# Expert FFN slice widths, and the per-expert scatter split into two token halves

A Trainium2 kernel in Tile, reviewed for correctness before it was run.

## The reference

~~~python
import math
import jax, jax.numpy as jnp
from jax import lax
import numpy as np
D_MODEL = 1024
BATCH = 1
SEQ = 256
DEPTH = 2
HEAD_DIM = 64
NA_HEADS = 8
NA_WIDTH = NA_HEADS * HEAD_DIM
GRID_W = 64
NA_KH_MAX = 8
NA_KW = 16
NA_QCOLS = 16
NA_KCOLS = NA_QCOLS + NA_KW
SW_HEADS = 8
SW_KV_HEADS = 2
SW_GROUP = SW_HEADS // SW_KV_HEADS
SW_WIDTH = SW_HEADS * HEAD_DIM
SW_KV_WIDTH = SW_KV_HEADS * HEAD_DIM
SW_WINDOW = 128
SW_BLOCK = 128
ROT_DIM = HEAD_DIM // 4
ROPE_THETA = 500000.0
OFF_QNA = NA_WIDTH
OFF_KNA = 2 * NA_WIDTH
OFF_VNA = 3 * NA_WIDTH
OFF_QSW = OFF_VNA + SW_WIDTH
OFF_KSW = OFF_QSW + SW_KV_WIDTH
OFF_VSW = OFF_KSW + SW_KV_WIDTH
N_BRANCHES = 2
PROJ_COLS = OFF_VSW + N_BRANCHES * D_MODEL
D_FF_DENSE = 2816
N_EXPERTS = 8
TOP_K = 2
D_FF_EXPERT = 3584
N_DENSE_LAYERS = (DEPTH + 1) // 2
N_MOE_LAYERS = DEPTH // 2
DEEPNORM_ALPHA = (2 * DEPTH) ** 0.25
DEEPNORM_BETA = (8 * DEPTH) ** -0.25
LN_EPS = 1e-5
NEG_INF = -1e30
kernel_name = "hybrid_natten_swa_moe_deepnorm"
def layer_norm(x, g, b):
    xf = x.astype(jnp.float32)
    mu = jnp.mean(xf, axis=-1, keepdims=True)
    var = jnp.mean(jnp.square(xf - mu), axis=-1, keepdims=True)
    return ((xf - mu) * lax.rsqrt(var + LN_EPS)).astype(x.dtype) * g + b
def partial_rotary(x, pos):
    half = ROT_DIM // 2
    inv_freq = 1.0 / (ROPE_THETA ** (jnp.arange(0, ROT_DIM, 2, dtype=jnp.float32) / ROT_DIM))
    ang = pos.astype(jnp.float32)[:, None] * inv_freq[None, :]
    cos = jnp.cos(ang)[None, :, None, :]
    sin = jnp.sin(ang)[None, :, None, :]
    x1 = x[..., :half].astype(jnp.float32)
    x2 = x[..., half:ROT_DIM].astype(jnp.float32)
    rot = jnp.concatenate([x1 * cos - x2 * sin, x2 * cos + x1 * sin], axis=-1).astype(x.dtype)
    return jnp.concatenate([rot, x[..., ROT_DIM:]], axis=-1)
def neighbourhood_attention(q, k, v, rpb):
    B, S, H, D = q.shape
    rows = S // GRID_W
    kh = min(NA_KH_MAX, rows)
    n_cb = GRID_W // NA_QCOLS
    r = np.arange(rows)
    row_start = np.clip(r - kh // 2, 0, rows - kh)
    key_rows = row_start[:, None] + np.arange(kh)[None, :]
    cb_start = np.clip(np.arange(n_cb) * NA_QCOLS - NA_KW // 2, 0, GRID_W - NA_KCOLS)
    key_cols = cb_start[:, None] + np.arange(NA_KCOLS)[None, :]
    key_tok = (key_rows[:, None, :, None] * GRID_W + key_cols[None, :, None, :])
    key_tok = key_tok.reshape(rows, n_cb, kh * NA_KCOLS)
    kg = jnp.take(k, key_tok, axis=1)
    vg = jnp.take(v, key_tok, axis=1)
    qb = q.reshape(B, rows, n_cb, NA_QCOLS, H, D)
    s = jnp.einsum('brjqhd,brjkhd->brjhqk', qb, kg,
                   preferred_element_type=jnp.float32) * (D ** -0.5)
    qcol = np.arange(n_cb)[:, None] * NA_QCOLS + np.arange(NA_QCOLS)[None, :]
    qcs = np.clip(qcol - NA_KW // 2, 0, GRID_W - NA_KW)
    kcol = key_cols[:, None, :]
    valid = (kcol >= qcs[..., None]) & (kcol < qcs[..., None] + NA_KW)
    dr = key_rows - r[:, None] + (NA_KH_MAX - 1)
    dc = np.clip(kcol - qcol[..., None] + (NA_KW - 1), 0, 2 * NA_KW - 2)
    dri = dr[:, None, None, :, None]
    dci = dc[None, :, :, None, :]
    bias = rpb[:, dri, dci].astype(jnp.float32)
    mask = np.broadcast_to(valid[None, :, :, None, :], (rows, n_cb, NA_QCOLS, kh, NA_KCOLS))
    bias = jnp.where(mask[None], bias, NEG_INF)
    bias = bias.reshape(H, rows, n_cb, NA_QCOLS, kh * NA_KCOLS).transpose(1, 2, 0, 3, 4)
    p = jax.nn.softmax(s + bias[None], axis=-1)
    o = jnp.einsum('brjhqk,brjkhd->brjqhd', p.astype(v.dtype), vg)
    return o.reshape(B, S, H * D)
def sliding_window_attention(q, k, v, sink):
    B, S, HQ, D = q.shape
    nb = S // SW_BLOCK
    pad = ((0, 0), (SW_BLOCK, SW_BLOCK), (0, 0), (0, 0))
    kp = jnp.pad(k, pad).reshape(B, nb + 2, SW_BLOCK, SW_KV_HEADS, D)
    vp = jnp.pad(v, pad).reshape(B, nb + 2, SW_BLOCK, SW_KV_HEADS, D)
    kb = jnp.concatenate([kp[:, :-2], kp[:, 1:-1], kp[:, 2:]], axis=2)
    vb = jnp.concatenate([vp[:, :-2], vp[:, 1:-1], vp[:, 2:]], axis=2)
    qb = q.reshape(B, nb, SW_BLOCK, SW_KV_HEADS, SW_GROUP, D)
    s = jnp.einsum('bnqkgd,bnskd->bnkgqs', qb, kb,
                   preferred_element_type=jnp.float32) * (D ** -0.5)
    qpos = np.arange(SW_BLOCK)[:, None] + SW_BLOCK
    kpos = np.arange(3 * SW_BLOCK)[None, :]
    band = np.abs(qpos - kpos) <= SW_WINDOW
    kabs = np.arange(nb)[:, None, None] * SW_BLOCK + kpos[None] - SW_BLOCK
    valid = band[None] & (kabs >= 0) & (kabs < S)
    s = jnp.where(valid[None, :, None, None], s, NEG_INF)
    sink_logit = sink.astype(jnp.float32).reshape(SW_KV_HEADS, SW_GROUP)[None, None, :, :, None, None]
    m = jnp.maximum(jnp.max(s, axis=-1, keepdims=True), sink_logit)
    p = jnp.exp(s - m)
    denom = jnp.sum(p, axis=-1, keepdims=True) + jnp.exp(sink_logit - m)
    o = jnp.einsum('bnkgqs,bnskd->bnqkgd', (p / denom).astype(v.dtype), vb)
    return o.reshape(B, S, HQ * D)
def mixer_block(x, w_in, b_gate, rpb, sink, w_branch_na, w_branch_sw, w_out):
    B, S, _ = x.shape
    proj = x @ w_in
    q_na, k_na, v_na, q_sw, k_sw, v_sw, gate_logits = jnp.split(
        proj, [OFF_QNA, OFF_KNA, OFF_VNA, OFF_QSW, OFF_KSW, OFF_VSW], axis=-1)
    hs = lambda t, h: t.reshape(B, S, h, HEAD_DIM)
    y_na = neighbourhood_attention(hs(q_na, NA_HEADS), hs(k_na, NA_HEADS), hs(v_na, NA_HEADS), rpb)
    pos = jnp.arange(S, dtype=jnp.int32)
    qs = partial_rotary(hs(q_sw, SW_HEADS), pos)
    ks = partial_rotary(hs(k_sw, SW_KV_HEADS), pos)
    y_sw = sliding_window_attention(qs, ks, hs(v_sw, SW_KV_HEADS), sink)
    y_na = y_na @ w_branch_na
    y_sw = y_sw @ w_branch_sw
    gates = jax.nn.sigmoid((gate_logits + b_gate).astype(jnp.float32)).astype(x.dtype)
    g_na, g_sw = jnp.split(gates, N_BRANCHES, axis=-1)
    return (g_na * y_na + g_sw * y_sw) @ w_out
def swiglu(x, w_gate, w_up, w_down):
    return (jax.nn.silu(x @ w_gate) * (x @ w_up)) @ w_down
def moe_swiglu(x, w_router, w_gate, w_up, w_down):
    B, S, D = x.shape
    xt = x.reshape(B * S, D)
    logits = (xt @ w_router).astype(jnp.float32)
    top_vals, top_idx = lax.top_k(logits, TOP_K)
    top_w = jax.nn.softmax(top_vals, axis=-1)
    combine = jnp.sum(jax.nn.one_hot(top_idx, N_EXPERTS, dtype=jnp.float32) * top_w[..., None], axis=1)
    combine = combine.astype(x.dtype)
    y = jnp.zeros_like(xt)
    for e in range(N_EXPERTS):
        y = y + combine[:, e:e + 1] * swiglu(xt, w_gate[e], w_up[e], w_down[e])
    return y.reshape(B, S, D)
def setup_inputs(seed: int = 0) -> dict:
    key = jax.random.key(seed)
    ks = jax.random.split(key, 24)
    f32 = jnp.float32
    nrm = lambda k, shape, scale: jax.random.normal(k, shape, f32) * scale
    beta = DEEPNORM_BETA
    col_scale = np.ones((PROJ_COLS,), np.float32)
    col_scale[OFF_KNA:OFF_VNA] = beta
    col_scale[OFF_KSW:OFF_VSW] = beta
    w_in = nrm(ks[1], (DEPTH, D_MODEL, PROJ_COLS), D_MODEL ** -0.5) * jnp.asarray(col_scale)
    return {
        "x": nrm(ks[0], (BATCH, SEQ, D_MODEL), 1.0),
        "emb_ln_g": 1.0 + nrm(ks[2], (D_MODEL,), 0.02),
        "emb_ln_b": nrm(ks[3], (D_MODEL,), 0.02),
        "w_in": w_in,
        "b_gate": nrm(ks[4], (DEPTH, N_BRANCHES * D_MODEL), 0.1),
        "na_rpb": nrm(ks[5], (DEPTH, NA_HEADS, 2 * NA_KH_MAX - 1, 2 * NA_KW - 1), 0.2),
        "sw_sink": nrm(ks[6], (DEPTH, SW_HEADS), 0.5),
        "w_branch_na": nrm(ks[7], (DEPTH, NA_WIDTH, D_MODEL), beta * NA_WIDTH ** -0.5),
        "w_branch_sw": nrm(ks[8], (DEPTH, SW_WIDTH, D_MODEL), beta * SW_WIDTH ** -0.5),
        "w_out": nrm(ks[9], (DEPTH, D_MODEL, D_MODEL), beta * D_MODEL ** -0.5),
        "ln1_g": 1.0 + nrm(ks[10], (DEPTH, D_MODEL), 0.02),
        "ln1_b": nrm(ks[11], (DEPTH, D_MODEL), 0.02),
        "ffn_w_gate": nrm(ks[12], (N_DENSE_LAYERS, D_MODEL, D_FF_DENSE), beta * D_MODEL ** -0.5),
        "ffn_w_up": nrm(ks[13], (N_DENSE_LAYERS, D_MODEL, D_FF_DENSE), beta * D_MODEL ** -0.5),
        "ffn_w_down": nrm(ks[14], (N_DENSE_LAYERS, D_FF_DENSE, D_MODEL), beta * D_FF_DENSE ** -0.5),
        "moe_router": nrm(ks[15], (N_MOE_LAYERS, D_MODEL, N_EXPERTS), D_MODEL ** -0.5),
        "moe_w_gate": nrm(ks[16], (N_MOE_LAYERS, N_EXPERTS, D_MODEL, D_FF_EXPERT), beta * D_MODEL ** -0.5),
        "moe_w_up": nrm(ks[17], (N_MOE_LAYERS, N_EXPERTS, D_MODEL, D_FF_EXPERT), beta * D_MODEL ** -0.5),
        "moe_w_down": nrm(ks[18], (N_MOE_LAYERS, N_EXPERTS, D_FF_EXPERT, D_MODEL), beta * D_FF_EXPERT ** -0.5),
        "ln2_g": 1.0 + nrm(ks[19], (DEPTH, D_MODEL), 0.02),
        "ln2_b": nrm(ks[20], (DEPTH, D_MODEL), 0.02),
    }
def reference(x, emb_ln_g, emb_ln_b, w_in, b_gate, na_rpb, sw_sink, w_branch_na, w_branch_sw,
              w_out, ln1_g, ln1_b, ffn_w_gate, ffn_w_up, ffn_w_down, moe_router, moe_w_gate,
              moe_w_up, moe_w_down, ln2_g, ln2_b):
    x = layer_norm(x, emb_ln_g, emb_ln_b)
    for layer in range(DEPTH):
        m = mixer_block(x, w_in[layer], b_gate[layer], na_rpb[layer], sw_sink[layer],
                        w_branch_na[layer], w_branch_sw[layer], w_out[layer])
        x = layer_norm(DEEPNORM_ALPHA * x + m, ln1_g[layer], ln1_b[layer])
        i = layer // 2
        if layer % 2 == 0:
            f = swiglu(x, ffn_w_gate[i], ffn_w_up[i], ffn_w_down[i])
        else:
            f = moe_swiglu(x, moe_router[i], moe_w_gate[i], moe_w_up[i], moe_w_down[i])
        x = layer_norm(DEEPNORM_ALPHA * x + f, ln2_g[layer], ln2_b[layer])
    return x
_drawn_inputs = setup_inputs
def setup_inputs(seed=0):
    import zlib
    import numpy as np
    out = dict(_drawn_inputs(seed))
    spreads = {}
    factors = {'emb_ln_g': 2.745,
     'emb_ln_b': 2.985,
     'b_gate': 8.0,
     'na_rpb': 8.0,
     'sw_sink': 8.0,
     'w_branch_na': 4.019,
     'w_branch_sw': 6.347,
     'w_out': 3.41}
    for name, (base, spread) in spreads.items():
        noise = np.random.default_rng([zlib.crc32(name.encode()), seed]).standard_normal(out[name].shape)
        drawn = base * np.exp(spread * noise) if base else spread * noise
        out[name] = __import__('jax').numpy.asarray(drawn.astype(out[name].dtype))
    for name, factor in factors.items():
        out[name] = (out[name] * factor).astype(out[name].dtype)
    return out
~~~

## The kernel before

This version passed the check below.

Parts that the change does not touch are left out, as marked.

~~~python
import math
from contextlib import ExitStack
import numpy as np
import concourse.bass as bass
import concourse.tile as tile
from concourse import mybir
from concourse.bass import ds
from concourse._compat import with_exitstack
F32 = mybir.dt.float32
F32R = mybir.dt.float32r
BF16 = mybir.dt.bfloat16
I32 = mybir.dt.int32
AF = mybir.ActivationFunctionType
OP = mybir.AluOpType
AX = mybir.AxisListType
S, D, DEPTH = 256, 1024, 2
KC = D // 128
HD = 64
NH = 8
GRID_W, NA_KW = 64, 16
PROJ = 4352
FD, FE, NE = 2816, 3584, 8
ALPHA = (2 * DEPTH) ** 0.25
EPS = 1e-5
NEG = -1e30
RPB_R, RPB_C = 15, 31
TAB = 5 * RPB_C + 64
EARLY, LAST = (1, 5), 4
PE, ACT, DVE, SP = (mybir.EngineType.PE, mybir.EngineType.Activation, mybir.EngineType.DVE, mybir.EngineType.SP)
SA, SB = 64, 32
SLOTS = SA + SB
C_COS, C_SIN, C_SWM, C_NAM, C_TRI, C_IOTA, C_LOW, C_ID, C_END = np.cumsum(
# ... lines 33 to 54 left out
def tile_encoder(ctx: ExitStack, tc: tile.TileContext, x_in, emb_g, emb_b, w_in, b_gate, na_rpb, sw_sink,
# ... lines 56 to 59 left out
    cp = ctx.enter_context(tc.tile_pool(name="consts", bufs=1))
    wp = ctx.enter_context(tc.tile_pool(name="weights", bufs=4))
    xp = ctx.enter_context(tc.tile_pool(name="xres", bufs=1))
    bp = ctx.enter_context(tc.tile_pool(name="branches", bufs=1))
    rp = ctx.enter_context(tc.tile_pool(name="route", bufs=1))
    sp = ctx.enter_context(tc.tile_pool(name="small", bufs=4))
    pp = ctx.enter_context(tc.tile_pool(name="psum", bufs=4, space=bass.MemoryType.PSUM))
    def mm_bank():
        return pp.tile([128, 512], F32, tag="mm", name="mm")
    def acc_bank(i):
        return pp.tile([128, 512], F32, tag=f"a{i}", name=f"a{i}", bufs=1)
    flip = [0]
    part = [0]
    def part_tile(shape, name, step=1, dt=F32):
        k = (part[0] + 1) % 2
        part[0] += step
        return sp.tile(shape, dt, tag=f"part{k}", name=name, bufs=1)
    def tr_bank():
        flip[0] ^= 1
        return acc_bank(2 + flip[0])
# ... lines 80 to 82 left out
    xt = xp.tile([128, 2, D], F32, name="x")
# ... lines 84 to 86 left out
    pcol = cp.tile([128, 96], F32, name="pcol")
    ident = cp.tile([128, 128], F32, name="ident")
# ... lines 89 to 91 left out
    cst = cp.tile([128, C_ID - C_TRI], F32, name="cst")
# ... lines 93 to 95 left out
    sinks = cp.tile([128, DEPTH, NH], F32, name="sinks")
# ... lines 97 to 99 left out
    ones = rp.tile([128, 128], BF16, name="ones")
    pool.memset(ones, 1.0)
    def warm(n):
        ps = mm_bank().rearrange("p (a b) -> p a b", a=4)
        for _ in range(n):
            pe.matmul(ps, ones, ones[:, None, :].to_broadcast([128, 4, 128]), start=True, stop=True)
    eps = cp.tile([128, 1], F32, name="eps")
# ... lines 107 to 116 left out
    def raw_tile(room=None, dt=F32):
        turn[0] += 1
        if room is None and rooms:
            p, tag, bufs = rooms[turn[0] % len(rooms)]
            return p.tile([128, 2048], dt, tag=tag, name="raw", **bufs)
        if room:
            return extra[0].tile([128, 2048], dt, tag="xraw", name="xraw")
        return wp.tile([128, 2048], dt, tag="raw", name="raw")
    def split_tile(name):
        nth[0] += 1
        if nth[0] // 2 % 4 == 3:
            return wp.tile([128, 2048], F32R, tag=name + "4", name=name, bufs=1)
        return wp.tile([128, 2048], F32R, tag=name, name=name, bufs=3)
    def load_w(src, a, b, loads=1, splits=1):
# ... lines 131 to 134 left out
        lo = split_tile("lo")[:, :a * b].rearrange("p (a b) -> p a b", a=a)
        behind, after = hold and hold[0] <= 0, hold[1:]
        if hold:
            hold[0] -= 1
# ... lines 139 to 146 left out
        with ExitStack() as es:
            if behind and after[1]:
                es.enter_context(tc.issue_after(after[1]))
            eng = splitters.pop() if splitters else dve
            for i in range(0, a, a // splits):
                p = slice(i, i + a // splits)
# ... lines 153 to 164 left out
    def ln_stats(v):
        st = sp.tile([128, 2, 6], F32, name="bnst")
        mv = sp.tile([128, 2], F32, name="bnmv")
        rs = sp.tile([128, 1], F32, name="bnrs")
# ... lines 169 to 177 left out
    def bcast(v, eng=pool):
        g = xp.tile([128, D], F32, tag="gb", name="gb", bufs=1)
# ... lines 180 to 189 left out
    def new_xT():
        return (xp.tile([128, KC, S], F32R, tag="xTh", name="xTh"),
                xp.tile([128, KC, S], F32R, tag="xTl", name="xTl"))
    def to_xT(x, ln, t, hi, lo, full=None, mid=None):
        tk = slice(t * 128, (t + 1) * 128)
        fs = []
        for c4 in range(2):
            cs = slice(4 * c4, 4 * c4 + 4)
            ps = mm_bank().rearrange("p (c s) -> p c s", c=4)
            for i in range(4):
                c = 4 * c4 + i
# ... lines 201 to 205 left out
            for i in range(4):
# ... lines 207 to 209 left out
                else:
                    a = act.activation(f[:, i], ps[:, i], AF.Identity, bias=b, scale=g)
            fs.append((cs, f))
        if full is not None:
            return a
# ... lines 215 to 227 left out
    def mixer(l, xh, xl, rest, x, mp, close_attention, early):
        ap = open_pool("att%d" % l, 1, "right")
        win = w_in[l].rearrange("(c p) n -> p c n", p=128)
        att = ap.tile([128, C_TRI], F32, name="att")
# ... lines 232 to 237 left out
        def proj_x(ws, n, t, evict, between=None):
            ps = mm_bank()[:, :n]
            tk = slice(t * 128, (t + 1) * 128)
            with ExitStack() as es:
                for c in range(KC):
                    wh, wl = ws[c // 4]
                    if between and c == 2:
                        es.enter_context(tc.manual_schedule(engines={PE}))
                        between()
                    mm3(ps, xh[:, c, tk], xl[:, c, tk], wh[:, c % 4], wl[:, c % 4], c == 0, c == 7)
            return evict(t, ps)
        def proj_w(c0, evict):
            wh, wl = load_w(win[:, :, c0:c0 + 256], 8, 256)
            ps = mm_bank().rearrange("p (m s) -> p m s", m=2)
            for m in range(2):
                for c in range(KC):
# ... lines 254 to 256 left out
        qksw = ap.tile([128, 2, 10, HD], F32, tag="qksw", name="qksw")
        vsw = ap.tile([128, 2, 2, HD], F32, name="vsw")
        vna = ap.tile([128, 2, NH, HD], F32, name="vna")
        qkT = ap.tile([128, 2, 4, S], F32, tag="qkT", name="qkT")
        qsT = ap.tile([128, 4, S], F32, name="qsT")
        ksT = ap.tile([128, 2, S], F32, name="ksT")
        gates = [mp.tile([128, 2, S], F32, tag="gm", name="gate", bufs=8) for _ in range(8)]
# ... lines 264 to 295 left out
        rope = ap.tile([128, 3, 2, 10, 8], F32, tag="pt", name="rope", bufs=2)
# ... lines 297 to 303 left out
        kdup = ap.tile([128, 2, 2, 2, HD], F32, tag="pt", name="kdup", bufs=2)
        for i in range(2):
            dve.tensor_copy(kdup[:, :, :, i], qksw[:, :, 8:10])
        for c2 in range(3):
            ps = tr_bank().rearrange("p (c s) -> p c s", c=2)
            for i in range(2):
                for t in range(2):
# ... lines 311 to 316 left out
        def scores(qT, kT, sc, add, sink):
            pss = [mm_bank().rearrange("p (t s) -> p t s", t=2) for _ in range(2)]
            for qt in range(2):
                for i in range(2):
                    pr = slice(i * 64, (i + 1) * 64)
                    pe.matmul(pss[i][:, qt], qT[pr, qt * 128:(qt + 1) * 128], kT[pr], start=True, stop=True)
            for i in range(2):
                dve.tensor_add(sc[:, i], pss[i], sc[:, i] if add is None else add)
            nm = sp.tile([128, 4], F32, name="nm")
            sc4 = sc.rearrange("p i t s -> p (i t) s")
            den = sp.tile([128, 4], F32, name="den")
            rec = sp.tile([128, 4], F32, name="rec")
# ... lines 329 to 336 left out
            if sink is not None:
                es = sp.tile([128, 4], F32, name="es")
# ... lines 339 to 344 left out
        def attend(sc, v, yh, yl, rev=False):
            pts = []
            for i in range(2):
                ps = tr_bank().rearrange("p (k s) -> p k s", k=2)
                for kc in range(2):
                    for qt in range(2):
                        pe.transpose(ps[:, kc, qt * 128:(qt + 1) * 128], sc[:, i, qt, kc * 128:(kc + 1) * 128], ident)
                pt = ap.tile([128, 2, S], F32, tag="pt", name="pt", bufs=2)
                if rev:
                    act.activation(pt.rearrange("p k (b s) -> p (k b) s", s=64), backward(ps), AF.Copy)
                else:
                    act.activation(pt, ps, AF.Copy)
                pts.append(pt)
            def out():
                yb = y_bank()[:, :S]
                for kc in range(2):
                    for i in range(2):
                        pe.matmul(yb[i * 64:(i + 1) * 64], v(kc, i), pts[i][:, kc], start=kc == 0, stop=kc == 1)
                act.activation(yh, yb, AF.Copy)
                dve.tensor_sub(yl, yb, yh)
            return out
        sw = bp.tile([128, 2, 4, S], F32R, tag="br0", name="sw")
        na = bp.tile([128, 2, 4, S], F32R, tag="br1", name="na")
        swh, swl, nah, nal = sw[:, 0], sw[:, 1], na[:, 0], na[:, 1]
        def sw_scores(c):
            sc = ap.tile([128, 2, 2, S], F32, tag="sc", name="sc", bufs=3)
            scores(qsT[:, c], ksT[:, c // 2], sc, swm, sinks[:, l, 2 * c:2 * c + 2, None])
            return lambda: attend(sc, lambda kc, i: vsw[:, kc, c // 2], swh[:, c], swl[:, c])
        def na_table(h):
            tab = xp.tile([128, 4, TAB], F32, tag="gb", name="tab", bufs=1)
# ... lines 375 to 380 left out
        def na_bias(c, tab):
            if c:
                sc = ap.tile([128, 2, 2, S], F32, tag="sc", name="nb", bufs=3)
            else:
                sc = ap.tile([128, 2, 2, S], F32, tag="qksw", name="nb0")
# ... lines 386 to 392 left out
        def na_scores(c, sc):
            scores(qkT[:, 0, c], qkT[:, 1, c], sc, None, None)
            return lambda: attend(sc, lambda kc, i: vna[:, kc, 2 * c + i], nah[:, c], nal[:, c], True)
        def ev_qk(c):
            o = qkT[:, c // 2, 2 * (c % 2):2 * (c % 2) + 2]
            if c >= 2:
                return lambda ps: act.activation(o, ps, AF.Copy)
            return lambda ps: act.activation(o.rearrange("p k (b s) -> p (k b) s", s=64), backward(ps), AF.Copy,
                                             scale=0.125)
        def ev_gate(j):
# ... lines 403 to 412 left out
        for u in range(12):
            proj_w(u * 256 if u < 4 else 2304 + (u - 4) * 256, ev_qk(u) if u < 4 else ev_gate(u - 4))
            if out:
                out()
            scored = sw_scores(u) if u < 4 else na_scores(u - 4, nbs.pop(u - 4)) if u < 8 else None
            out = turned and turned()
            turned = scored
            if u in (3, 4):
# ... lines 421 to 425 left out
        for n in range(2):
            ws = [load_w(wb[l].rearrange("(c p) n -> p c n", p=128)[:, :, n * 512:(n + 1) * 512], 4, 512)
                  for wb in (w_bna, w_bsw)]
            for mi in range(4):
                m = n * 4 + mi
                cs = slice(mi * 128, (mi + 1) * 128)
                ps = mm_bank().rearrange("p (b s) -> p b s", b=2)
                for b, (yh, yl) in enumerate(((nah, nal), (swh, swl))):
                    wh, wl = ws[b]
# ... lines 435 to 439 left out
                mg = mp.tile([128, 2, S], F32R, tag="gm", name="merged", bufs=8)
                act.activation(mg[:, 0], tm[:, 0], AF.Copy)
                dve.tensor_sub(mg[:, 1], tm[:, 0], mg[:, 0])
                merged.append(mg)
        wo = w_out[l].rearrange("(c p) n -> p c n", p=128)
        wos = [[load_w(wo[:, kh * 4:kh * 4 + 4, n * 512:(n + 1) * 512], 4, 512) for kh in range(2)] for n in range(2)]
# ... lines 446 to 466 left out
    def open_pool(name, bufs, side):
        es = ExitStack()
        p = es.enter_context(tc.tile_pool(name=name, bufs=bufs, side=side, reuse_waits="tile"))
        pools[name] = es
        return p
    def dense_ffn(x, xh, xl, rest, fp, early):
# ... lines 473 to 476 left out
        NJ = FD // 256
        def load_gu(j):
            return [load_w(w[:, :, j * 256:(j + 1) * 256], 8, 256) for w in (wg, wu)]
        def new_h():
            return (fp.tile([128, 2, S], F32R, name="hh", bufs=4), fp.tile([128, 2, S], F32R, name="hl", bufs=4))
        def first():
# ... lines 483 to 486 left out
            for t in range(2):
                tk = slice(t * 128, (t + 1) * 128)
                ps = mm_bank().rearrange("p (b s) -> p b s", b=2)
                for b, (wh, wl) in enumerate(ws):
                    with ExitStack() as es:
# ... lines 492 to 496 left out
                h = fp.tile([128, S], F32, name="h", bufs=3)
                with tc.issue_after(out.ins):
                    act.activation(h, ps[:, 0], AF.Silu)
                dve.tensor_mul(h, h, ps[:, 1])
                hts.append(h)
            yield hh, hl
            for t, h in enumerate(hts):
                tk = slice(t * 128, (t + 1) * 128)
                ps = mm_bank().rearrange("p (m s) -> p m s", m=4)[:, 0:2]
                for m in range(2):
                    pe.transpose(ps[:, m], h[:, m * 128:(m + 1) * 128], ident)
# ... lines 508 to 510 left out
        def gate_up(j):
            ws = load_gu(j)
            hh, hl = new_h()
            for m in range(2):
                cs = slice(m * 128, (m + 1) * 128)
                ps = mm_bank().rearrange("p (b s) -> p b s", b=2)
                for b, (wh, wl) in enumerate(ws):
                    for c in range(KC):
                        mm3(ps[:, b], wh[:, c, cs], wl[:, c, cs], xh[:, c], xl[:, c], c == 0, c == 7)
                h = fp.tile([128, S], F32, name="h", bufs=3)
# ... lines 521 to 527 left out
        def down(j, t, h, d):
            tk = slice(t * 128, (t + 1) * 128)
            (hh, hl), (dh, dl) = h, d
            for n in range(2):
                ns = slice(n * 512, (n + 1) * 512)
                for m in range(2):
                    mm3(accs[2 * t + n], hh[:, m, tk], hl[:, m, tk], dh[:, m, ns], dl[:, m, ns],
                        j == 0 and m == 0, j == NJ - 1 and m == 1)
        steps = first()
        hs = [next(steps)]
        for j in range(1, NJ):
            hs.append(gate_up(j))
            if j == 1:
                next(steps)
# ... lines 542 to 546 left out
        for t in range(2):
            for j in range(NJ - LAST, NJ):
                with ExitStack() as es:
                    if t and j >= NJ - 2:
                        es.enter_context(tc.manual_schedule(engines={PE}))
                        if j == NJ - 2:
# ... lines 553 to 562 left out
    def rest(ln, g, b):
        def part():
            out = to_xT(xt, ln, 1, *xT)
            if ln == 0:
                return lambda: ln_apply(xt, bcast(g, nc.sync), b, pool)
            hold_back(0, *out)
            ln_apply(xt, bcast(g), b, pool)
# ... lines 570 to 573 left out
    with tc.manual_schedule(engines={PE, ACT, DVE}):
        warm(12)
        second = ln_stats(xt[:, 1])
        to_xT(xt, 0, 0, *nxt, mid=lambda: ln_norm(xt[:, 1], second))
        warm(6)
    xT = list(nxt)
    with tc.tile_pool(name="mix0", bufs=1) as mp:
        mixer(0, *xT, rest(0, emb_g, emb_b), xt, mp, lambda ap: pools["att0"].close(), early(1))
    xT = list(nxt)
    with tc.tile_pool(name="ffn0", bufs=1) as fp:
# ... lines 584 to 586 left out
    def prefetch_room(ap):
        pools["att1"].close()
        extra.append(open_pool("wextra", 7, "right"))
        ctx.push(pools["wextra"])
        rt["wr"] = wr = xp.tile([128, KC, 32], F32, tag="gb", name="wr", bufs=1)
        pool.memset(wr, 0.0)
        pool.dma_start(wr[:, :, 0:NE], router[0].rearrange("(c p) e -> p c e", p=128))
    trib = rp.tile([128, 128], BF16, name="trib")
    pool.tensor_copy(trib, tri)
    lg = rp.tile([128, 2, NE], F32, name="lg")
    rank = rp.tile([128, 2, NE], F32, name="rank")
    Ab = rp.tile([128, 2, NE], BF16, name="Ab")
    A = rp.tile([128, 2, NE], F32, name="A")
    pos = rp.tile([128, 2, NE], F32, name="pos")
    cnt_f = rp.tile([128, NE], F32, name="cnt_f")
    def route(t):
        tk = slice(t * 128, (t + 1) * 128)
        if not t:
            rt["xth"] = bp.tile([128, 2, D], F32R, tag="br0", name="xth")
            rt["xtl"] = bp.tile([128, 2, D], F32R, tag="br1", name="xtl")
            rt["xfull"] = xp.tile([128, KC, S], F32, tag="xTh", name="xfull")
# ... lines 608 to 612 left out
        yield
        ps = mm_bank()
        for c in range(KC):
            r = slice(32 * (c % 4), 32 * (c % 4) + 32)
# ... lines 617 to 619 left out
        yield m
        ps = mm_bank()[:, :128]
        m = pe.transpose(ps, lgT, ident)
        dve.tensor_reduce(lg[:, t], ps.rearrange("p (g e) -> p e g", g=4)[:, 0:NE], axis=AX.X, op=OP.add)
# ... lines 624 to 634 left out
        yield m
        ps = mm_bank()
        if t:
            pe.matmul(ps[:, 0:8], ones, Ab[:, 0], start=True, stop=False)
# ... lines 639 to 647 left out
    with tc.tile_pool(name="mix1", bufs=1, reuse_waits="tile") as mp:
        mixer(1, *xT, rest(2, ln2_g[0], ln2_b[0]), xt, mp, prefetch_room, routed)
    ep = ctx.enter_context(tc.tile_pool(name="moe", bufs=1, reuse_waits="tile"))
    xth, xtl = rt["xth"], rt["xtl"]
    def route_weights():
        oh = [ep.tile([128, 2, NE], F32, name=f"oh{i}") for i in range(2)]
        v = [ep.tile([128, 2], F32, name=f"v{i}") for i in range(2)]
        tmp = ep.tile([128, 2, NE], F32, name="rt_tmp")
# ... lines 656 to 659 left out
        w1 = ep.tile([128, 2], F32, name="w1")
# ... lines 661 to 666 left out
        comb = ep.tile([128, 2, NE], F32, name="comb")
# ... lines 668 to 671 left out
    FIXED = 2
    RANK_AT = [3, 0, 4, 1, 2, 5]
    WIDE = [True] * FIXED + [r < 3 for r in RANK_AT]
    def take_turns(comb):
        n, own = NE - FIXED, slice(FIXED, NE)
        who = ep.tile([128, n], I32, name="who")
        cap, left = (ep.tile([128, NE], F32, name=v) for v in ("cap", "left"))
        cmax = ep.tile([128, 1], F32, name="cmax")
        cmi = ep.tile([128, 1], I32, name="cmi")
        c = cnt_f[:, own]
        this, other = c[:, :, None].to_broadcast([128, n, n]), c[:, None, :].to_broadcast([128, n, n])
        g, q = (ep.tile([128, n, n], F32, name="turn%d" % i) for i in range(2))
# ... lines 684 to 687 left out
        rk = ep.tile([128, n], F32, name="turn_rk")
# ... lines 689 to 692 left out
        for k, v in enumerate((pos, comb)):
            o = ep.tile([128, 2, NE], F32, name="turn_v%d" % k)
            dve.tensor_copy(o[:, :, 0:FIXED], v[:, :, 0:FIXED])
            for t in range(2):
                dve.tensor_mul(q, g, v[:, t, None, own].to_broadcast([128, n, n]))
                dve.tensor_reduce(o[:, t, own], q, axis=AX.X, op=OP.add)
            res.append(o)
        dve.tensor_mul(q, g, iota[:, None, FIXED - 1:NE - 1].to_broadcast([128, n, n]))
        at = ep.tile([128, n], F32, name="turn_at")
        dve.tensor_reduce(at, q, axis=AX.X, op=OP.add)
        dve.tensor_copy(who, at)
        dve.memset(cap, float(SLOTS))
        dve.tensor_scalar(cap[:, own], rk, sum(WIDE) - FIXED - 0.5, float(SB), op0=OP.is_lt, op1=OP.mult)
        dve.tensor_scalar(cap[:, own], cap[:, own], float(SA), None, op0=OP.add)
        dve.tensor_sub(left, cnt_f, cap)
        dve.reduce_max(cmax, left, axis=AX.X)
        dve.tensor_scalar(cmi, cmax, float(SLOTS), None, op0=OP.add)
        return res[0], res[1], who, cap, cmi
    def gather(S_sel, n, bank=lambda c2: mm_bank()):
        gx = xp.tile([128, KC, 256], F32, tag="xTh", name="gx")[:, :, :n]
        pss = {}
        def token_tile(c2, t):
            if not t:
                pss[c2] = bank(c2).rearrange("p (c s) -> p c s", c=2)[:, :, :n]
            for i in range(2):
                c = 2 * c2 + i
                for k, src in enumerate((xth, xtl)):
                    pe.matmul(pss[c2][:, i], src[:, t, c * 128:(c + 1) * 128], S_sel[:, t], start=i + k + t == 0,
                              stop=i + k + t == 3)
        def out(c2):
            g, b = ln_col(3, 2 * c2)
            act.activation(gx[:, 2 * c2], pss[c2][:, 0], AF.Identity, bias=b, scale=g)
            g, b = ln_col(3, 2 * c2 + 1)
            dve.tensor_scalar(gx[:, 2 * c2 + 1], pss[c2][:, 1], g, b, op0=OP.mult, op1=OP.add)
        def step(c2):
            for t in range(2):
                token_tile(c2, t)
            out(c2)
        return gx, [lambda c2=c2: step(c2) for c2 in range(KC // 2)], (token_tile, out)
    def select(S_sel, sl, pcols, ts=(0, 1)):
        for t in ts:
            dve.tensor_scalar(S_sel[:, t, sl], iota, pcols(t), None, op0=OP.is_equal)
    SLICES = [(0, 1024), (1024, 1024), (2048, 1024), (3072, 512)]
    LASTJ = len(SLICES) - 1
    pack = {}
    def new_pack():
        pk = xp.tile([128, 256], F32, tag="gb", name="pack", bufs=1)
        pool.tensor_copy(pk[:, 0:128].rearrange("p (a s) -> p a s", a=2),
                         iota[:, None, 0:SA].to_broadcast([128, 2, SA]))
        pool.tensor_copy(pk[:, 128:256].rearrange("p (a s) -> p a s", a=4),
                         iota[:, None, SA:SLOTS].to_broadcast([128, 4, SB]))
        pack["rows"] = pk
    def expert_start(pcols, wide=True):
        S2 = part_tile([128, 2, 256], "S2")
        na = 1 + wide
        for t in range(2):
            dve.tensor_scalar(S2[:, t, 0:128 * na], pack["rows"][:, 0:128 * na], pcols(t), None, op0=OP.is_equal)
        ps = tr_bank().rearrange("p (a s) -> p a s", a=2)
        for a in range(na):
            for t in range(2):
                pe.transpose(ps[:, a, t * 128:(t + 1) * 128], S2[:, t, a * 128:(a + 1) * 128], ident)
        ST = ep.tile([128, 2, S], F32, name="ST")
        dve.tensor_copy(ST[:, 0:na], ps[:, 0:na])
        return ST
    def gate_up(wg, wu, gx, j, wide=True):
        c0, W = SLICES[j]
        nk, Q = 2048 // W, W // 4
        A, B = [], mm_bank() if wide else None
        for b, w in enumerate((wg, wu)):
            A.append(mm_bank())
            sets = [A[b][:, 0:Q], A[b][:, Q:2 * Q]] + ([B[:, b * 256:b * 256 + Q]] if wide else [])
            for kk in range(KC // nk):
                wt = load_raw(w[:, kk * nk:(kk + 1) * nk, c0:c0 + W], nk, W)
                for k in range(nk):
                    c = kk * nk + k
                    for s, out in enumerate(sets):
                        for q in range(4):
                            pe.matmul(out[q * 32:q * 32 + 32], gx[:, c, s * 32:s * 32 + 32],
                                      wt[:, k, q * Q:(q + 1) * Q], start=c == 0 and s != 1, stop=c == KC - 1 and s != 0)
        n = 3 if wide else 2
        h = part_tile([128, 512], "eh")[:, 0:2 * Q]
# ... lines 774 to 776 left out
        if wide:
            hb = ep.tile([128, 256], F32, name="hb")[:, 0:Q]
            act.activation(hb, B[:, 0:Q], AF.Silu)
            dve.tensor_mul(hb, hb, B[:, 256:256 + Q])
            parts.append((hb, 1))
        return parts
    def h_turn(parts):
        hT = ep.tile([128, 768], F32, name="hT", bufs=2)
        out = []
        at = 0
        for v, n in parts:
            N = v.shape[1]
            nb = N // n // 32
            dve.transpose(hT[:, at:at + N], v.rearrange("p (s f b) -> p s b f", s=n, f=32))
            out += [hT[:, at + i * 32 * nb:at + (i + 1) * 32 * nb].rearrange("p (b s) -> p b s", b=nb)
                    for i in range(n)]
            at += N
        return out
    def down(wd, hT, yb, j, between=(), final=False):
        between = list(between)
        c0, W = SLICES[j]
        nb = W // 128
        for m in range(nb):
            if m % 2 == 0:
                wt = load_raw(wd[:, c0:c0 + W].rearrange("e (p b) n -> p (e b) n", b=nb)[:, m:m + 2], 2, 1024,
                              1 + (final and m + 2 == nb))
            w = wt[:, m % 2]
            first, last = j == m == 0, j == LASTJ and m == nb - 1
            for n in range(2):
                for s in range(2):
                    r = n * 64 + s * 32
                    pe.matmul(yb[0][r:r + 32], hT[s][:, m], w[:, n * 512:(n + 1) * 512], start=first, stop=last)
            if len(yb) > 1:
                for n in range(2 * (m % 2)):
                    for i in range(2):
                        r = n * 64 + i * 32
                        pe.matmul(yb[1][r:r + 32], hT[2][:, m - 1 + i], wt[:, i, n * 512:(n + 1) * 512],
                                  start=j == 0 and m == 1, stop=last)
            if between and m % 2:
                between.pop(0)()
    def expert_out(yb):
        y = ep.tile([128, 2, 512], F32, name="y")
        act.activation(y[:, 0], yb[0], AF.Copy)
        if len(yb) > 1:
            dve.tensor_copy(y[:, 1], yb[1])
        return y[:, 0:len(yb)]
    def scatter(ST, y, ccols, t):
        tk = slice(t * 128, (t + 1) * 128)
        pss = [tr_bank() for _ in range(2)]
        k = y.shape[1]
        for a in range(k):
            for n in range(2):
                r = slice(n * 64, n * 64 + 64)
                pe.matmul(pss[n], ST[r, a, tk], y[r, a], start=a == 0, stop=a == k - 1)
        for n in range(2):
            ns = slice(n * 512, (n + 1) * 512)
            dve.scalar_tensor_tensor(xt[:, t, ns], pss[n], ccols(t), xt[:, t, ns], op0=OP.mult, op1=OP.add)
    def expert_end(ST, y, ccols):
        for t in range(2):
            scatter(ST, y, ccols, t)
    st = rp.tile([128, 2, 2, 6], F32, name="out_st")
    mv = rp.tile([128, 2, 2], F32, name="out_mv")
    sd = rp.tile([128, 2], F32, name="out_sd")
    nm = rp.tile([128, 1], F32, name="out_nm")
    def out_part(t):
        for n in range(2):
            dve.bn_stats(st[:, t, n], xt[:, t, n * 512:(n + 1) * 512])
    def out_stats(t):
        dve.bn_aggr(mv[:, t], st[:, t])
        act.activation(sd[:, t:t + 1], mv[:, t, 1:2], AF.Sqrt, bias=eps)
        dve.reciprocal(sd[:, t:t + 1], sd[:, t:t + 1])
        if t:
            dve.scalar_tensor_tensor(nm, mv[:, 1, 0:1], -1.0, sd[:, 1:2], op0=OP.mult, op1=OP.mult)
    mgv = moe_g[0].rearrange("e (c p) n -> p e c n", p=128)
    muv = moe_u[0].rearrange("e (c p) n -> p e c n", p=128)
    turns = []
    def pair_select(Sp, pi, ts=(0, 1)):
        for i in range(2):
            e = 2 * pi + i
            src = turns[0] if turns else pos
            select(Sp, slice(i * 128, (i + 1) * 128), lambda t: src[:, t, e:e + 1], ts)
    def pair_start(pi):
        Sp = ep.tile([128, 2, 256], F32R, name="Sp")
        pair_select(Sp, pi)
        gx, steps, _ = gather(Sp, 256)
        return Sp, gx, steps
    rooms += ([(extra[0], "xraw", {})] * 7 + [(wp, "raw", {})] * 4 + [(wp, "hi4", {"bufs": 1}), (wp, "lo4", {"bufs": 1})]
              + [(wp, "hi", {"bufs": 3}), (wp, "lo", {"bufs": 3})] * 3 + [(xp, "xTl", {})])
    turn[0] = -1
    Sp = ep.tile([128, 2, 256], F32R, name="Sp")
    gx, _, (gather_tile, gather_out) = gather(Sp, 256, acc_bank)
    with tc.manual_schedule(engines={PE}):
        steps = route(1)
        next(steps)
        next(routed)
        pair_select(Sp, 0, (0,))
        warm(4)
        next(steps)
# ... lines 875 to 880 left out
        warm(4)
        pair_select(Sp, 0, (1,))
        for c2 in range(KC // 2):
            gather_tile(c2, 1)
            gather_out(c2)
    pair = Sp, gx, None
    ln_apply(xt, bcast(ln1_g[1]), ln1_b[1], pool)
    for t in range(2):
        pool.tensor_scalar(xt[:, t], xt[:, t], ALPHA, None, op0=OP.mult)
    new_pack()
    late = None
    ends = []
    for e in range(NE):
        Sp, gx, _ = pair
        hs = slice(e % 2 * 128, e % 2 * 128 + 128)
        wide = WIDE[e]
        if e < FIXED:
            wg, wu, wd = mgv[:, e], muv[:, e], moe_d[0, e:e + 1]
        else:
            it = nc.values_load(turns[2][0:1, e - FIXED:e - FIXED + 1], engines=[SP], min_val=0, max_val=NE - 1,
                                skip_runtime_bounds_check_because="a sum with one term, the index of an expert")
            wg, wu = (w[:, ds(it, 1)].rearrange("p e c n -> p (e c) n") for w in (mgv, muv))
            wd = moe_d[0, ds(it, 1)]
        for j in range(LASTJ + 1):
            final = e == NE - 1 and j == LASTJ
            with ExitStack() as es:
                if e == j == 0:
                    es.enter_context(tc.manual_schedule(engines={PE}))
                h = gate_up(wg, wu, gx[:, :, hs], j, wide)
            hT = h_turn(h)
            if e == 0 and j == 1:
                comb = route_weights()
                turns += take_turns(comb)
            steps = []
            if j == LASTJ and e % 2 and e + 1 < NE:
                pair = pair_start(e // 2 + 1)
                steps = pair[2]
            if j == 1 and ends:
                ends.pop()()
            if final:
                act.activation(sd[:, 0:1], eps, AF.Sqrt)
            if late:
                late(steps)
            if j == 1:
                ST = expert_start(lambda t: turns[0][:, t, e:e + 1], wide)
            if j == 0:
                yb = [acc_bank(n) for n in range(1 + wide)]
            def late(between, e=e, j=j, hT=hT, wd=wd, ST=ST if j else None, yb=yb, final=final):
                ccols = lambda t: turns[1][:, t, e:e + 1]
                down(wd, hT, yb, j, between, final)
                if j == LASTJ:
                    y = expert_out(yb)
                    if not final:
                        return ends.append(lambda: expert_end(ST, y, ccols))
                    for t in range(2):
                        scatter(ST, y, ccols, t)
                        out_part(t)
                        out_stats(t)
    with tc.manual_schedule(engines={PE}):
        late(())
    gbf = raw_tile(False)
    gf, bf = gbf[:, :D], gbf[:, D:]
    pool.dma_start(gf, ln2_g[1].partition_broadcast(128))
    pool.dma_start(bf, ln2_b[1].partition_broadcast(128))
    _, _, _, cap, cmi = turns
    cnt = nc.values_load(cmi[0:1, 0:1], min_val=0, max_val=S)
    with tc.If(cnt > SLOTS):
        only_extra[0] = True
        new_pack()
        dve.tensor_scalar(cap, cap, -float(SLOTS), None, op0=OP.add)
        dve.tensor_sub(pos, pos, cap[:, None, :].to_broadcast([128, 2, NE]))
        with tc.For_i(0, -(-(S - SA) // SLOTS), 1):
            dve.tensor_scalar(pos, pos, -float(SLOTS), None, op0=OP.add)
            with tc.For_i(0, NE, 1) as e:
                pe_col = ep.tile([128, 2, 1], F32, name="pe_col")
                ce_col = ep.tile([128, 2, 1], F32, name="ce_col")
                dve.tensor_copy(pe_col, pos[:, :, ds(e, 1)])
                dve.tensor_copy(ce_col, comb[:, :, ds(e, 1)])
                Sp = ep.tile([128, 2, 256], F32R, name="Sp")
                select(Sp, slice(0, 128), lambda t: pe_col[:, t])
                gx, steps, _ = gather(Sp[:, :, 0:128], 128)
                for step in steps:
                    step()
                wg, wu = (w[:, ds(e, 1)].rearrange("p e c n -> p (e c) n") for w in (mgv, muv))
                wd = moe_d[0, ds(e, 1)]
                ST = expert_start(lambda t: pe_col[:, t])
                yb = [acc_bank(n) for n in range(2)]
                for j in range(LASTJ + 1):
                    down(wd, h_turn(gate_up(wg, wu, gx, j)), yb, j)
                expert_end(ST, expert_out(yb), lambda t: ce_col[:, t])
        for t in range(2):
            out_part(t)
            out_stats(t)
    ov = out[0].rearrange("(t p) d -> p t d", p=128)
    with tc.manual_schedule(engines={ACT, DVE}):
        for t, n in ((1, 1), (0, 0), (0, 1), (1, 0)):
            mean, rs = mv[:, t, 0:1], sd[:, t:t + 1]
            ns = slice(n * 512, (n + 1) * 512)
            v = xt[:, t, ns]
            if t and n:
                act.activation(v, v, AF.Identity, bias=nm, scale=rs)
                pool.tensor_mul(v, v, gf[:, ns])
                pool.tensor_add(v, v, bf[:, ns])
            else:
                dve.scalar_tensor_tensor(v, v, mean, gf[:, ns], op0=OP.subtract, op1=OP.mult)
                dve.scalar_tensor_tensor(v, v, rs, bf[:, ns], op0=OP.mult, op1=OP.add)
            nc.sync.dma_start(ov[:, t, ns], v)
_INS = ["x", "emb_ln_g", "emb_ln_b", "w_in", "b_gate", "na_rpb", "sw_sink", "w_branch_na", "w_branch_sw", "w_out",
        "ln1_g", "ln1_b", "ffn_w_gate", "ffn_w_up", "ffn_w_down", "moe_router", "moe_w_gate", "moe_w_up",
        "moe_w_down", "ln2_g", "ln2_b"]
_OUTS = [((1, S, D), "float32")]
def kernel(**inputs):
    import numpy as _np
    import concourse.bacc as _bacc
    import concourse.tile as _tile
    from concourse import mybir as _mybir
    from concourse.bass_utils import run_bass_kernel_spmd as _run
    nc = _bacc.Bacc("TRN2", target_bir_lowering=False, num_devices=1, dynamic_dma_scratch_size=2048)
    arrays, args = {}, []
    cols = [inputs["emb_ln_g"], inputs["emb_ln_b"]]
    for w, l in (("ln1", 0), ("ln2", 0), ("ln1", 1)):
        cols += [inputs[w + "_g"][l], inputs[w + "_b"][l]]
    cols += [v for v in inputs["b_gate"]]
    laid = {"consts": make_consts(),
            "pcol": _np.ascontiguousarray(_np.concatenate([_np.asarray(v).reshape(-1, 128) for v in cols]).T)}
    for name in _INS + ["pcol", "consts"]:
        a = laid[name] if name in laid else _np.ascontiguousarray(inputs[name])
        arrays[f"in_{name}_dram"] = a
        args.append(nc.dram_tensor(f"in_{name}_dram", a.shape, _mybir.dt.from_np(a.dtype), kind="ExternalInput").ap())
    for i, (shape, dtype) in enumerate(_OUTS):
        dt = _mybir.dt.from_np(_np.dtype(dtype))
        args.append(nc.dram_tensor(f"out_{i}_dram", shape, dt, kind="ExternalOutput").ap())
# ... lines 1013 to 1017 left out
~~~

## The change

The 3584 hidden columns of each expert are cut into 1024, 1024, 768 and 768 instead of three wide slices and one of 512, so that the tail of an expert keeps the tensor engine busier. The scatter of a finished expert becomes two entries in `ends`. One is issued before the next expert's first down projection and one after it, so that a short burst of matmuls no longer waits on the two transpose banks. The last expert's scatter takes its banks from the `mm` rotation, which is idle by then.

~~~diff
--- before.py
+++ after.py
@@ -731,9 +731,9 @@
         return gx, [lambda c2=c2: step(c2) for c2 in range(KC // 2)], (token_tile, out)
     def select(S_sel, sl, pcols, ts=(0, 1)):
         for t in ts:
             dve.tensor_scalar(S_sel[:, t, sl], iota, pcols(t), None, op0=OP.is_equal)
-    SLICES = [(0, 1024), (1024, 1024), (2048, 1024), (3072, 512)]
+    SLICES = [(0, 1024), (1024, 1024), (2048, 768), (2816, 768)]
     LASTJ = len(SLICES) - 1
     pack = {}
     def new_pack():
         pk = xp.tile([128, 256], F32, tag="gb", name="pack", bufs=1)
@@ -819,22 +819,19 @@
         act.activation(y[:, 0], yb[0], AF.Copy)
         if len(yb) > 1:
             dve.tensor_copy(y[:, 1], yb[1])
         return y[:, 0:len(yb)]
-    def scatter(ST, y, ccols, t):
+    def scatter(ST, y, ccols, t, bank=tr_bank):
         tk = slice(t * 128, (t + 1) * 128)
-        pss = [tr_bank() for _ in range(2)]
+        pss = [bank() for _ in range(2)]
         k = y.shape[1]
         for a in range(k):
             for n in range(2):
                 r = slice(n * 64, n * 64 + 64)
                 pe.matmul(pss[n], ST[r, a, tk], y[r, a], start=a == 0, stop=a == k - 1)
         for n in range(2):
             ns = slice(n * 512, (n + 1) * 512)
             dve.scalar_tensor_tensor(xt[:, t, ns], pss[n], ccols(t), xt[:, t, ns], op0=OP.mult, op1=OP.add)
-    def expert_end(ST, y, ccols):
-        for t in range(2):
-            scatter(ST, y, ccols, t)
     st = rp.tile([128, 2, 2, 6], F32, name="out_st")
     mv = rp.tile([128, 2, 2], F32, name="out_mv")
     sd = rp.tile([128, 2], F32, name="out_sd")
     nm = rp.tile([128, 1], F32, name="out_nm")
@@ -915,13 +912,15 @@
             if j == LASTJ and e % 2 and e + 1 < NE:
                 pair = pair_start(e // 2 + 1)
                 steps = pair[2]
             if j == 1 and ends:
-                ends.pop()()
+                ends.pop(0)()
             if final:
                 act.activation(sd[:, 0:1], eps, AF.Sqrt)
             if late:
                 late(steps)
+            if j == 1 and ends:
+                ends.pop(0)()
             if j == 1:
                 ST = expert_start(lambda t: turns[0][:, t, e:e + 1], wide)
             if j == 0:
                 yb = [acc_bank(n) for n in range(1 + wide)]
@@ -930,11 +929,12 @@
                 down(wd, hT, yb, j, between, final)
                 if j == LASTJ:
                     y = expert_out(yb)
                     if not final:
-                        return ends.append(lambda: expert_end(ST, y, ccols))
+                        ends.extend(lambda t=t: scatter(ST, y, ccols, t) for t in range(2))
+                        return
                     for t in range(2):
-                        scatter(ST, y, ccols, t)
+                        scatter(ST, y, ccols, t, mm_bank)
                         out_part(t)
                         out_stats(t)
     with tc.manual_schedule(engines={PE}):
         late(())
@@ -966,9 +966,11 @@
                 ST = expert_start(lambda t: pe_col[:, t])
                 yb = [acc_bank(n) for n in range(2)]
                 for j in range(LASTJ + 1):
                     down(wd, h_turn(gate_up(wg, wu, gx, j)), yb, j)
-                expert_end(ST, expert_out(yb), lambda t: ce_col[:, t])
+                y = expert_out(yb)
+                for t in range(2):
+                    scatter(ST, y, lambda t: ce_col[:, t], t)
         for t in range(2):
             out_part(t)
             out_stats(t)
     ov = out[0].rearrange("(t p) d -> p t d", p=128)
~~~

## The check

The check is the build for the chip, then a run in the instruction-level simulator with its race detector on. The run must end, and the outputs must be finite and agree with the reference within bounds. The ways it can end:

A. it passes
B. a data race: two accesses to the same memory (SBUF, PSUM or DRAM) that nothing orders, a PSUM bank conflict among them
C. a semaphore race: a wait that different increments can meet, or an increment or clear that is not ordered with a wait and can change what the wait sees
D. deadlock or hang: instructions wait on each other for ever, whether the build finds the cycle, the simulator stops, or the run times out
E. NaN or inf turns up in an output or on the way
F. wrong values: finite, but they differ from the reference by more than the check allows
G. a read of memory that was never written or still holds another tile's data, or an access out of bounds
H. the build refuses the kernel: no space, an operand or instruction that the hardware rules do not allow, or a check of the builder such as low-precision accumulation
I. the chip stops the program with an error

## The review, before the run

**Slice geometry.** The slices cover 0..3584 without a gap. For W=768, `nk, Q = 2048 // W, W // 4` gives nk=2 and Q=192, so `KC // nk` is 4 loads of 2×768=1536 elements, within a 2048-element raw tile. `load_raw` is not shown. Every earlier call filled exactly 2048, so a missing `[:, :a * b]` there would now show; `load_w` slices in that way, so this is a small risk.

**PSUM in `gate_up`.** The sets occupy columns 0:192 and 192:384 of `A[b]`, and `b*256 : b*256+192` of `B`. All stay inside one bank. `start=c == 0 and s != 1` lets set 1 rely on the bits that set 0 cleared in the same bank and quadrant, which the Trainium skill's PSUM page permits for disjoint columns. The second start in `B` comes after the first group is complete and clears only bits. Safe.

**Transpose layout.** `h_turn` gets N=384, n=2, nb=6. Partition q·32+f, block b holds column q·192+f·6+b = p·6+b, which matches `"e (p b) n -> p (e b) n"` with b=6. `hT` uses 384+192=576 of 768 columns. Safe.

**Accumulation in `down`.** nb=6 is even, so the `m % 2` pairing for `yb[1]` holds. `first` and `last` still hit the first and last matmul once each. Safe.

**Steps interleaved into `down`.** This place deserves the least trust. At `j == LASTJ` of experts 1, 3 and 5, `pair_start` returns `KC // 2` = 4 gather steps, and `late(steps)` hands them to the pending down projection. That `late` was defined in the trip j=2, so it runs `down(..., 2, between, final)`.

Steps leave the list only through `if between and m % 2: between.pop(0)()`. With the old `SLICES[2]` of 1024, nb was 8 and m=1,3,5,7 gave four pops. With 768, nb is 6 and m=1,3,5 gives three.

`between = list(between)` is a local copy, nothing drains it after the loop, and the next trip unpacks `Sp, gx, _ = pair` and discards the list. The step with c2=3 is therefore never issued for pairs 1, 2 and 3.

That step is the only writer of `gx[:, 6]` and `gx[:, 7]`. Expert 2, j=0, then reads `gx[:, c, s * 32:s * 32 + 32]` for c=6 and 7 as the stationary operand. The new `gx` is a fresh tile of tag `xTh` with chunks 0..5 written. Its last two chunks are bytes of the previous `gx`, which pair 0 filled completely with `gather_out`. The simulator refuses this read of bytes still owned by an earlier tile. Without that refusal, six experts would multiply chunks 6 and 7 by the wrong tokens and the result would be finite but wrong.

**Scatter queue.** `ends` receives two closures with `t=t` bound, and `ST`, `y` and `ccols` belong to that call of `late`. Both are popped at j==1 of the next expert, before `expert_start` allocates the next `ST` and before the next `expert_out` allocates `y`. Pushes and pops balance at two per expert. Each scatter takes a2 and a3 once, and their readers come before the next use. Safe.

**Last expert.** Four `mm` banks serve two scatters of two banks each. All `gate_up` banks have been read by then, so no slot cycle appears.

**Overflow loop.** It runs every gather step explicitly with `for step in steps` and calls `scatter` for both halves, so the three-pop problem does not reach it.

**Weight rotation.** Loads per expert rise from 42 to 46 over 20 rooms. Each room's tag is still written in code order, so only the phase moves.

A: 0.04, B: 0.01, C: 0.01, D: 0.02, E: 0.03, F: 0.06, G: 0.79, H: 0.03, I: 0.01.

Forecast: G

## The result

The version read memory that it had not written, or went out of bounds.

~~~text
RuntimeError: Attempt to read data for sbuf tensor gx_7859 (id: 698) accessed memory that's potentially conflicting with
  - gx_5545 (line 712, id: 557)
~~~

## The repair

A later version passed the same check. Against the failing version:

~~~diff
--- before.py
+++ after.py
@@ -808,18 +808,20 @@
                     pe.matmul(yb[0][r:r + 32], hT[s][:, m], w[:, n * 512:(n + 1) * 512], start=first, stop=last)
             if len(yb) > 1:
                 for n in range(2 * (m % 2)):
                     for i in range(2):
                         r = n * 64 + i * 32
                         pe.matmul(yb[1][r:r + 32], hT[2][:, m - 1 + i], wt[:, i, n * 512:(n + 1) * 512],
                                   start=j == 0 and m == 1, stop=last)
             if between and m % 2:
                 between.pop(0)()
+        for step in between:
+            step()
     def expert_out(yb):
         y = ep.tile([128, 2, 512], F32, name="y")
         act.activation(y[:, 0], yb[0], AF.Copy)
         if len(yb) > 1:
             dve.tensor_copy(y[:, 1], yb[1])
         return y[:, 0:len(yb)]
     def scatter(ST, y, ccols, t, bank=tr_bank):
         tk = slice(t * 128, (t + 1) * 128)
         pss = [bank() for _ in range(2)]
~~~

## Why

**The fault.** It comes from the narrowed entry at index 2 of `SLICES` meeting an unchanged hand-out loop. The change turns `(2048, 1024), (3072, 512)` into `(2048, 768), (2816, 768)`. `down` still releases interleaved work only through `if between and m % 2:` followed by `between.pop(0)()`, so it runs at most `nb // 2` steps.

**The count.** `gather` returns one step per `c2 in range(KC // 2)`, which is four. `pair_start` is called when `j == LASTJ`, `e` is odd and another expert follows, so for e = 1, 3 and 5. In that trip `late(steps)` still refers to the closure defined in trip j = 2, because the closure for j = 3 is defined further down. It therefore calls `down` with j = 2.

- With a width of 1024, `nb = W // 128` is 8, the odd m are 1, 3, 5 and 7, and four steps run.
- With a width of 768, `nb` is 6, the odd m are 1, 3 and 5, and three steps run.

The fourth step, c2 = 3, stays in the local copy made by `between = list(between)`. `down` returns and the copy is lost. The caller does not notice: `Sp, gx, _ = pair` throws the original list away.

**From the lost step to the message.** The step for c2 = 3 is the only writer of `gx[:, 6]` and `gx[:, 7]`. The first reader in code order is `gate_up` of expert 2 at j = 0, which passes `gx[:, c, s * 32:s * 32 + 32]` to `pe.matmul` for every c from 0 to 7.

Every `gx` has the tag `xTh` in a pool with `bufs=1`, so all of them share one slot. The `gx` made before the loop had all four `gather_out(c2)` calls, so chunks 6 and 7 still belong to it. The tool says the same: a read for `gx_7859` touches memory of `gx_5545`, whose line 712 is the `gx = xp.tile(...)` line of `gather`. By this count the first such clash is between pair 1's tile and the one made before the loop. The message itself does not print the trip.

**The repair.** It adds `for step in between:` and `step()` after the m loop of `down`. The leftover step now runs in the same call, before the next trip's `gate_up` is written. All eight chunks of `gx` are then written by their own tile. This cures the fault: the missing computation is restored, and the check is not merely avoided. Where the hand-out loop already empties the list, or where `between` is empty as in `late(())` and the overflow loop, the added lines do nothing.

The repair has no other lines. The new slice widths, the split scatter, the two pops from `ends` and the use of `mm_bank` for the last scatter all remain in the version that passed, so none of them needed a change to pass this check.

**Not settled.** The failing run stopped at its first refused read. The same loss for the pairs started at e = 3 and e = 5 follows from the code but was not run.

## On a chip

Yes, by the code: chunks 6 and 7 of `gx` would keep the gathered columns from before the loop, so experts 2 to 7 would use the wrong rows for 256 of their 1024 input columns, giving finite wrong values with nothing in the kernel to signal it. This rests on the code alone; no run on a chip is shown.

## The review in hindsight

The review found the fault and chose the right letter. The deciding step was to ask which closure `late(steps)` runs: "That `late` was defined in the trip j=2". That put the slice at index 2, narrowed from 1024 to 768, and not the last slice, into the count, and "m=1,3,5 gives three" against four steps settled it. Looking only at the last slice would have shown the number of pops rising from two to three, because its `nb` grew from 4 to 6, and would not have explained why the earlier version passed.

The review then followed the lost step to its only outputs, `gx[:, 6]` and `gx[:, 7]`, and to the shared `xTh` slot. The tool's message, one `gx` against another, fits that chain. It also weighed wrong values against a refused read, and gave the simulator's rule as the reason for choosing the latter. The areas it called safe were left unchanged by the repair.

## What to carry to other kernels

When a loop hands out side work one item at a time, compare the number of items with the number of trips that hand one out (here only the odd m) for every shape the loop can take, and do it again whenever a tiling table changes. With deferred closures, first establish which trip's closure is being run, since its bound sizes decide the count. A loop that hands out such work should drain whatever is left after its last trip. A partly filled tile in a reused slot still holds its predecessor's bytes, so in this simulator a skipped writer shows up, when a matmul reads the part it skipped, as a read of another tile's memory; by the code, a chip would read the stale bytes without an error.
